# A change to a kernel

A Trainium2 kernel in raw Bass. Each change is traced through the code before it is run; then its result is given, and at the end why.

## The inputs

From the reference program:

~~~python
D_MODEL = 1024
BATCH = 1
SEQ = 1024
DEPTH = 1
D_MIX = D_MODEL
D_HGRN = D_MIX // 2
D_CONV = D_MIX - D_HGRN
HGRN_HEAD_DIM = 128
HGRN_HEADS = D_HGRN // HGRN_HEAD_DIM
CHUNK = 64
CONV_WIDTH = 31
CONV_PAD = CONV_WIDTH // 2
N_IN = 5 * D_HGRN + 2 * D_CONV
PEER_HEADS = 8
PEER_KEYS = 128
PEER_EXPERTS = PEER_KEYS * PEER_KEYS
PEER_TOPK = 16
PEER_DKEY = 256
PEER_HALF = PEER_DKEY // 2
PEER_BLOCK = 128
EPS = 1e-6
kernel_name = 'hgrn2_conformer_peer_hybrid_encoder'
_drawn_inputs = setup_inputs
def setup_inputs(seed: int = 0) -> dict:
    key = jax.random.key(seed)
    ks = jax.random.split(key, 24)
    nrm = jax.random.normal
    f32 = jnp.float32
    Dm = D_MODEL
    return {
        'x': nrm(ks[0], (BATCH, SEQ, Dm), f32),
        'c': nrm(ks[1], (BATCH, Dm), f32),
        'ada_w': nrm(ks[2], (DEPTH, Dm, 6 * Dm), f32) * (0.5 * Dm ** -0.5),
        'ada_b': nrm(ks[3], (DEPTH, 6 * Dm), f32) * 0.02,
        'norm_mix_g': 1.0 + 0.05 * nrm(ks[4], (DEPTH, Dm), f32),
        'w_in': nrm(ks[5], (DEPTH, Dm, N_IN), f32) * Dm ** -0.5,
        'lb_gamma_fwd': 0.1 * nrm(ks[6], (DEPTH + 1, D_HGRN), f32),
        'lb_gamma_bwd': 0.1 * nrm(ks[7], (DEPTH + 1, D_HGRN), f32),
        'hgrn_norm_g': 1.0 + 0.05 * nrm(ks[8], (DEPTH, D_HGRN), f32),
        'conv_w': nrm(ks[9], (DEPTH, CONV_WIDTH, D_CONV), f32) * CONV_WIDTH ** -0.5,
        'conv_b': 0.02 * nrm(ks[10], (DEPTH, D_CONV), f32),
        'conv_ln_g': 1.0 + 0.05 * nrm(ks[11], (DEPTH, D_CONV), f32),
        'conv_ln_b': 0.02 * nrm(ks[12], (DEPTH, D_CONV), f32),
        'w_out': nrm(ks[13], (DEPTH, D_MIX, Dm), f32) * D_MIX ** -0.5,
        'norm_ffn_g': 1.0 + 0.05 * nrm(ks[14], (DEPTH, Dm), f32),
        'peer_wq': nrm(ks[15], (DEPTH, Dm, PEER_HEADS * PEER_DKEY), f32) * Dm ** -0.5,
        'peer_keys1': nrm(ks[16], (DEPTH, PEER_KEYS, PEER_HALF), f32) * PEER_HALF ** -0.5,
        'peer_keys2': nrm(ks[17], (DEPTH, PEER_KEYS, PEER_HALF), f32) * PEER_HALF ** -0.5,
        'peer_u': nrm(ks[18], (DEPTH, PEER_EXPERTS, Dm), f32) * Dm ** -0.5,
        'peer_v': nrm(ks[19], (DEPTH, PEER_EXPERTS, Dm), f32),
        'final_ada_w': nrm(ks[20], (Dm, 2 * Dm), f32) * (0.5 * Dm ** -0.5),
        'final_ada_b': 0.02 * nrm(ks[21], (2 * Dm,), f32),
        'final_norm_g': 1.0 + 0.05 * nrm(ks[22], (Dm,), f32),
    }
def setup_inputs(seed=0):
    import zlib
    import numpy as np
    out = dict(_drawn_inputs(seed))
    spreads = {}
    factors = {'norm_mix_g': 2.798,
     'lb_gamma_fwd': 8.0,
     'lb_gamma_bwd': 8.0,
     'hgrn_norm_g': 3.813,
     'conv_b': 16.163,
     'conv_ln_g': 11.946,
     'conv_ln_b': 29.683,
     'norm_ffn_g': 3.073}
    for name, (base, spread) in spreads.items():
        noise = np.random.default_rng([zlib.crc32(name.encode()), seed]).standard_normal(out[name].shape)
        drawn = base * np.exp(spread * noise) if base else spread * noise
        out[name] = __import__('jax').numpy.asarray(drawn.astype(out[name].dtype))
    for name, factor in factors.items():
        out[name] = (out[name] * factor).astype(out[name].dtype)
    return out
~~~

## The kernel

This version passes the check below. Parts that the changes do not touch are left out, as marked.

~~~python
from contextlib import ExitStack
import numpy as np
import concourse.bass as bass
from concourse import mybir
F32 = mybir.dt.float32
BF16 = mybir.dt.bfloat16
F32R = mybir.dt.float32r
U32 = mybir.dt.uint32
I32 = mybir.dt.int32
ALU = mybir.AluOpType
ACT = mybir.ActivationFunctionType
AX = mybir.AxisListType
P = 128
T = 1024
D = 1024
DC = D // P
HALF = 512
HEADS = 4
CHUNK = 64
NCH = T // CHUNK
CONV_W = 31
PAD = CONV_W // 2
CONV_C = 4
DCONV = CONV_C * P
PROJ_HEAD = 5
TILES = [("sig", 0), ("glu", 0), ("sig", 1), ("glu", 1), ("ff", 0), ("fb", 0), ("sig", 2), ("glu", 2),
         ("q", 0), ("v", 0), ("sig", 3), ("glu", 3), ("q", 1), ("v", 1), ("ff", 1), ("fb", 1),
         ("g", 0), ("q", 2), ("ff", 2), ("fb", 2), ("v", 2), ("g", 1), ("ff", 3), ("fb", 3),
         ("q", 3), ("g", 2), ("v", 3), ("g", 3)]
# ... lines 30 to 35 stand in the diff
NB = T // P
WT = 32
EPS = 1e-6
LOWEST = -3.0e38
COL = {}
_at = 0
for _name, _n in (("mod_b", 64), ("g_mix", 8), ("g_ffn", 8), ("g_fin", 8), ("c", 8), ("g_hgrn", 4),
                  ("conv_b", 4), ("ln_g", 4), ("ln_b", 4), ("gam_f", 8), ("gam_b", 8),
                  ("conv_w", 4 * CONV_W)):
    COL[_name] = (_at, _at + _n)
    _at += _n
NCOL = _at
KB = 1024
BASE = 16512
R0 = BASE
F0 = BASE + 128 * KB
C0 = F0 + 72 * KB
CB = 7 * KB
class Mem:
    pass
def two(ap):
    return ap.rearrange("p (h t) -> p h t", h=2)
def rev(ap, back):
    return ap[:, ::-1] if back else ap
def by_half(ap):
    return ap.rearrange("p v (h c) -> p v h c", h=2)
def of_halves(ps):
    return ps[:, 0:HALF].rearrange("p (c v h r) -> p v h c r", c=DC // 2, v=2, h=2)[:, :, :, :, 0]
def constants(nc, m, io, sem):
    dma = sem("cols_in")
    with nc.Block() as block:
        @block.sync
        def _(sp):
            sp.dma_start(m.cols[:, :], io["cols"]).then_inc(dma, 16)
            sp.dma_start(m.keysT[:, :, :], io["keysT"]).then_inc(dma, 16)
            sp.wait_ge(dma, 32)
        @block.gpsimd
        def _(pool):
            pool.memset(m.ones[:, :], 1.0)
            pool.memset(m.eps[:, :], EPS)
            pool.memset(m.ident[:, :], 0.0)
            pool.iota(m.iota[:, :], [[1, KEYS]], base=0, channel_multiplier=0,
                      allow_small_or_imprecise_dtypes=True)
            pool.memset(m.mask[:, :, :], 1)
            pool.drain()
            pool.affine_select(out=m.ident[:, :], in_=m.ident[:, :], compare_op=ALU.not_equal, fill=1.0,
                               base=0, pattern=[[-1, P]], channel_multiplier=1)
            for back in range(2):
                sg = -1 if back else 1
                pool.affine_select(out=m.mask[:, back, :], in_=m.mask[:, back, :], compare_op=ALU.is_ge,
                                   fill=0, base=0, pattern=[[sg, P]], channel_multiplier=-sg)
            pool.drain()
            pool.memset(m.mask[0:CHUNK, :, CHUNK:P], 0)
            pool.memset(m.mask[CHUNK:P, :, 0:CHUNK], 0)
            pool.drain()
            pool.tensor_copy(m.turn[:, :], m.ident[:, :])
            pool.drain()
def step1(nc, m, io, sem):
    at = m.at
    x = at("s1_x", [P, DC, T], F32, F0)
    ada = at("s1_ada", [P, 2, DC, D], F32, R0 + 64 * KB)
    rows = at("s1_rows", [P, HALF], F32, F0 + 62 * KB)
    sq = at("s1_sq", [P, 2, T], F32, F0 + 32 * KB)
    r = at("s1_r", [P, T], F32, F0 + 48 * KB)
    raw = at("s1_raw", [P, 2, T], F32, F0 + 40 * KB)
    lbt = at("s1_lbt", [P, 8, HEADS], F32, F0 + 61 * KB)
    col = m.col
    ctx = ExitStack()
    with ctx:
# ... lines 105 to 121 left out
        def _(sp):
# ... lines 123 to 128 left out
            for n in range(2):
                sp.dma_start(raw[:, n, :], io["w_in"][n].rearrange("p k m -> p (k m)")).then_inc(w_in[n], 16)
# ... lines 131 to 135 left out
        def _(act):
# ... lines 137 to 148 left out
            for n in range(2):
                act.wait_ge(w_in[n], 16)
                act.activation(m.w_hi[n][:, :, :].rearrange("p k m -> p (k m)"), raw[:, n, :], ACT.Copy)\
# ... lines 152 to 156 left out
        def _(pool):
            for n in range(2):
                pool.wait_ge(w_rounded, n + 1)
                flat = [x[n][:, :, :].rearrange("p k m -> p (k m)") for x in (m.w_lo, m.w_hi)]
                pool.tensor_tensor(flat[0], raw[:, n, :], flat[1].bitcast(F32), ALU.subtract).then_inc(w_split, 1)
# ... lines 162 to 194 left out
        def _(dve):
# ... lines 196 to 200 left out
            for d in range(2):
                for l in range(2):
                    dve.tensor_tensor(lbt[:, 2 * d + l, :], gam[:, d, l, :], lbt[:, 4 + d, :], ALU.subtract)
# ... lines 204 to 227 left out
            def remainder(k):
                dve.wait_ge(hi_ready, k + 1)
                dve.tensor_tensor(m.hn_lo[:, :, k, :], two(x[:, k, :]), m.hn_hi[:, :, k, :].bitcast(F32), ALU.subtract)\
                   .then_inc(lo_ready, 1)
            for k in range(DC):
                dve.tensor_scalar(x[:, k, :], x[:, k, :], m.mods[:, 1, k:k + 1],
                                  m.mods[:, 0, k:k + 1], ALU.mult, ALU.add).then_inc(y_ready, 1)
                if k >= 2:
                    remainder(k - 2)
            for k in range(DC - 2, DC):
                remainder(k)
def raw_weights(m, name, raw_at):
    return [m.at(f"{name}_raw{s}", [P, DC, P], F32, raw_at + s * 4 * KB) for s in range(2)]
class Weights:
    def __init__(self, m, sem, name, raw):
        self.raw = raw
        self.hi, self.lo = m.w_hi, m.w_lo
        self.arrived = [sem(f"{name}_arrived{s}") for s in range(2)]
        self.rounded, self.split, self.used = sem(f"{name}_rounded"), sem(f"{name}_split"), sem(f"{name}_used")
    def begin(self, pe):
        for s in range(2):
            pe.sem_inc(self.arrived[s], 16)
        for count, start in ((self.rounded, 2), (self.split, 4), (self.used, 2)):
            pe.sem_inc(count, start)
    def load(self, sp, pair, s, src):
        sp.wait_ge(self.split, pair * 2 + s + 1)
        sp.dma_start(self.raw[s][:, :, :], src).then_inc(self.arrived[s], 16)
    def round(self, act, pair, s):
        act.wait_ge(self.arrived[s], pair * 16 + 16)
        act.wait_ge(self.used, pair * 2 + s + 1)
        act.activation(self.hi[s][:, :, :], self.raw[s][:, :, :], ACT.Copy).then_inc(self.rounded, 1)
    def remainder(self, pool, pair, s):
        pool.wait_ge(self.rounded, pair * 2 + s + 1)
        pool.tensor_tensor(self.lo[s][:, :, :], self.raw[s][:, :, :], self.hi[s][:, :, :].bitcast(F32),
                           ALU.subtract).then_inc(self.split, 1)
    def ready(self, pe, pair, s):
        pe.wait_ge(self.split, pair * 2 + s + 3)
# ... lines 265 to 284 left out
def scan_of(m, dve, d, h):
# ... lines 286 to 292 left out
    dve.tensor_tensor(chunks(m.head.qr[d][:, :]), b, spread(mid), ALU.subtract)
    dve.tensor_tensor(chunks(m.head.ku[d][:, :]), spread(last), b, ALU.subtract)
    return dve.drain()
def front(nc, m, io, sem):
    at, col = m.at, m.col
    hd = m.head
    W = 4 * KB
    f = [F0 + n * W for n in range(18)]
    e = R0 + 80 * KB
    low, kk, q, vT, o = hd.low, hd.kk, hd.q, hd.vT, hd.o
    qe, ku, qr, kr = hd.qe, hd.ku, hd.qr, hd.kr
    acc = at("s2_acc", [P, CONV_C, T], F32, e)
    hp = at("s2_hp", [P, T + 2 * PAD], F32, e + 16 * KB)
    work = at("s2_work", [P, T], F32, e + 21 * KB)
    rows2 = at("s2_rows2", [P, HALF], F32, e + 29 * KB)
    rows4 = at("s2_rows4", [P, D], F32, e + 40 * KB)
    conv_sq = [at(f"s2_sq{s}", [P, T], F32, (f[7], e + 40 * KB)[s]) for s in range(2)]
    abuf = at("s2_abuf", [P, T], F32, f[6])
    sig = at("s2_sig", [P, T], F32, f[7])
    ada = at("s2_ada", [P, 6, D], F32, f[8])
    state = [at(f"s3_state{d}", [P, NCH, P], F32, e + 8 * KB * d) for d in range(2)]
    st = [at(f"s3_st{d}", [P, NB, P], F32, e + 16 * KB + W * d) for d in range(2)]
    kt = [at(f"s3_kt{d}", [P, NB, P], F32, e + 24 * KB + W * d) for d in range(2)]
    sq = at("s3_sq", [P, T], F32, e + 24 * KB)
    r = at("s3_r", [P, T], F32, e + 40 * KB)
    g = at("s3_g", [P, T], F32, f[6])
    vtok = at("s3_vtok", [P, NB, P], F32, f[7])
    dec = m.dec
    ctx = ExitStack()
    with ctx:
        w = Weights(m, sem, "s2w", m.front_raw)
        ps = m.ps
        po = ctx.enter_context(nc.psum_tensor("s2_po", [P, T], F32))
        pv = ctx.enter_context(nc.psum_tensor("s2_pv", [P, T], F32))
        pm = [pv[:, b * HALF:(b + 1) * HALF] for b in range(2)]
        sig_ready, a_ready, glu_done, evac = sem("s2_sig_r"), sem("s2_a_r"), sem("s2_glu"), sem("s2_evac")
        conv_done, mu_ready, d_ready, conv_sq_ready, conv_sq_used = (sem(f"s2_{n}") for n in ("conv", "mu", "d", "sqr", "squ"))
        var_ready, var_taken, conv_root, xr, conv_stored = (sem(f"s2_{n}") for n in ("var", "vart", "root", "xr", "out"))
        ada_in = [sem(f"s2_ada_in{s}") for s in range(6)]
        ada_used, mod_ready, mod_taken, zeroed = sem("s2_adau"), sem("s2_mod"), sem("s2_modt"), sem("s2_zeroed")
        row_ready, row_taken, reset_ready = sem("s2_row_r"), sem("s2_row_t"), sem("s2_reset")
        st_zero, state_zero = sem("s3_st_zero"), sem("s3_state_zero")
        k_ready = [sem(f"s3_k_r{d}") for d in range(2)]
        log_ready = [sem(f"s3_log{d}") for d in range(2)]
        prep = [sem(f"s3_prep{d}") for d in range(2)]
        powers = [sem(f"s3_pow{d}") for d in range(2)]
        ku_power = [sem(f"s3_kup{d}") for d in range(2)]
        ku_ready = [sem(f"s3_ku_r{d}") for d in range(2)]
        factors = [sem(f"s3_fac{d}") for d in range(2)]
        q_ready, v_ready, g_ready = sem("s3_q_r"), sem("s3_v_r"), sem("s3_g_r")
        v_turned, vtok_ready = sem("s3_vturn"), sem("s3_vtok_r")
        pm_ready = [sem(f"s3_pm_r{s}") for s in range(2)]
        pm_used = [sem(f"s3_pm_u{s}") for s in range(2)]
        o_ready, o_copied, sq_ready = sem("s3_o_r"), sem("s3_o_c"), sem("s3_sq_r")
        mix_hi, lo_pool, lo_dve, mixed = sem("s3_mix_hi"), sem("s3_lo_pool"), sem("s3_lo_dve"), sem("s3_mixed")
        mix_in = [sem(f"s3_mix_in{i}") for i in range(2 * HEADS - 1)]
        next_in = sem("s3_next_in")
        root, done, stored = sem("s3_root"), sem("s3_done"), sem("s3_stored")
        block = ctx.enter_context(nc.Block())
        def allowed(quad, d):
            t0 = quad // 2 * CHUNK + (quad % 2 * 32 if d == 0 else 0)
            t1 = quad // 2 * CHUNK + (CHUNK if d == 0 else quad % 2 * 32 + 32)
            return slice(32 * quad, 32 * quad + 32), t0, t1
        def place(part, d, odd, i):
            first = odd if d == 0 else 1 - odd
            n = 4 * part + 2 * i + first
            return n, (NCH - 1 - n if d else n)
        def row_items(k):
            return [(v, v, k) for v in range(6)]
        FROM_DRAM = [HEADS + c for c in range(CONV_C)] + list(range(HEADS - 1))
# ... lines 363 to 368 stand in the diff
        def _(sp):
            for n in range(2, NT):
                k = n - ADA_AT
                if 0 <= k < DC:
                    if k:
                        sp.wait_ge(ada_used, k)
# ... lines 375 to 381 stand in the diff
            for i, k in enumerate(FROM_DRAM):
                if k < HEADS:
                    sp.wait_ge(stored, 16 * (k + 1))
                sp.dma_start(raw[i][:, :], m.mix[k]).then_inc(mix_in[i], 16)
            sp.wait_ge(o_ready, HEADS)
            for i in range(2):
                sp.dma_start(next_x[:, i, :], io["xT"][i]).then_inc(next_in, 16)
                sp.dma_start(next_w[i][:, :, :], io["w_out"][2 + i]).then_inc(next_in, 16)
            sp.wait_ge(next_in, 64)
        @block.gpsimd
        def _(pool):
            for n in range(2, 4):
                w.remainder(pool, n // 2, n % 2)
            pool.memset(hd.reset[:, :], 1.0)
# ... lines 396 to 402 stand in the diff
                pool.memset(st[d][:, :, :], 0.0)
            pool.drain().then_inc(st_zero, 1)
            pool.wait_ge(conv_stored, 16 * CONV_C)
            for d in range(2):
                pool.memset(state[d][:, 0, :], 0.0)
            pool.drain().then_inc(state_zero, 1)
            for n in range(20, NT + 2):
                w.remainder(pool, n // 2, n % 2)
            for i, k in enumerate(FROM_DRAM):
                if i % 2 == 0:
                    pool.wait_ge(mix_hi, i + 1)
                    pool.tensor_tensor(m.hn_lo[:, :, k, :], two(raw[i][:, :]), m.hn_hi[:, :, k, :].bitcast(F32),
                                       ALU.subtract).then_inc(lo_pool, 1)
        @block.tensor
# ... lines 417 to 423 stand in the diff
                        pe.wait_ge(glu_done, 1)
                    else:
                        pe.wait_ge(evac, n - 2)
                mm = project(pe, ps[n % 2], w.hi[n % 2], w.lo[n % 2], m.hn_hi, m.hn_lo, ks)
                if DC - 1 in ks:
                    mm.then_inc(w.used, 1)
            def project_tiles(*tiles):
                for kind, h in tiles:
                    project_part(tile_of(kind, h), range(DC))
            def ada_rows(k):
                for s in range(6):
                    pe.wait_ge(ada_in[s], 16 * (k + 1))
                for h in range(2):
                    for v in range(4):
                        pe.matmul(po[32 * v:32 * v + 1, h * HALF:(h + 1) * HALF], m.cact[:, k:k + 1],
                                  ada[:, v, h * HALF:(h + 1) * HALF], start=(k == 0), stop=(k == DC - 1))
                for v in range(2):
                    for h in range(2):
                        part = 32 * (2 * v + h)
                        mm = pe.matmul(pv[part:part + 1, 0:HALF], m.cact[:, k:k + 1],
                                       ada[:, 4 + v, h * HALF:(h + 1) * HALF], start=(k == 0), stop=(k == DC - 1))
                mm.then_inc(ada_used, 1)
            def columns():
                pe.wait_ge(row_taken, 1)
                for c in range(DC):
                    pe.transpose(po[:, c * P:(c + 1) * P], rows4[:, c * P:(c + 1) * P], m.ident[:, :])
                for c in range(DC // 2):
                    pe.transpose(pv[:, c * P:(c + 1) * P], rows2[:, c * P:(c + 1) * P], m.ident[:, :])
                pe.drain().then_inc(mod_ready, 1)
            def means(cs):
                for c in cs:
                    pe.wait_ge(conv_done, c + 1)
                    for h in range(2):
                        pe.matmul(po[:, h * HALF:(h + 1) * HALF], m.ones[:, :],
                                  acc[:, c, h * HALF:(h + 1) * HALF], start=(c == 0), stop=(c == CONV_C - 1))
            def recurrence(h):
                count = [0, 0]
                def batch(i, make):
                    b = i % 2
                    if 9 * h + count[b]:
                        pe.wait_ge(pm_used[b], 9 * h + count[b])
                    count[b] += 1
                    for j in range(4):
                        mm = make(pm[b][:, j * P:(j + 1) * P], j)
                    mm.then_inc(pm_ready[b], 1)
                pe.wait_ge(v_ready, h + 1)
                if h:
                    pe.wait_ge(o_copied, h)
                    pe.wait_ge(sq_ready, h)
                else:
                    pe.wait_ge(d_ready, CONV_C)
                for b in range(NB):
                    mm = pe.transpose(po[:, b * P:(b + 1) * P], vT[:, b * P:(b + 1) * P], m.ident[:, :])
                mm.then_inc(v_turned, 1)
                if not h:
                    pe.wait_ge(var_taken, 1)
                for d in range(2):
                    pe.wait_ge(ku_ready[d], h + 1)
                    for half in range(2):
                        batch(half, lambda out, j: pe.transpose(
                            out, ku[d][:, (4 * half + j) * P:(4 * half + j + 1) * P], m.ident[:, :]))
                for d in range(2):
                    pe.wait_ge(factors[d], h + 1)
                    for half in range(2):
                        def scores(out, j):
                            c = (4 * half + j) * P
                            for quad in range(4):
                                rows, t0, t1 = allowed(quad, d)
                                mm = pe.matmul(out[rows, t0:t1], kr[d][:, c + 32 * quad:c + 32 * quad + 32],
                                               qr[d][:, c + t0:c + t1], start=True, stop=True)
                            return mm
                        batch(half, scores)
                if h == 1:
                    project_tiles(("v", 2))
                pe.wait_ge(vtok_ready, h + 1)
                inside = tile_of("g", h) if h else tile_of("ff", 2)
                for part in range(4):
                    for odd in range(2):
                        def products(out, j):
                            d = j // 2
                            n, c = place(part, d, odd, j % 2)
                            rows = slice(odd * CHUNK, (odd + 1) * CHUNK)
                            return pe.matmul(out, kt[d][rows, c // 2, :], vtok[rows, c // 2, :], start=True, stop=True)
                        batch(odd, products)
                    project_part(inside, range(2 * part, 2 * part + 2))
                for b in range(2):
                    pe.wait_ge(pm_used[b], 9 * h + 8)
                for b in range(NB):
                    c = slice(b * P, (b + 1) * P)
                    pe.matmul(po[:, c], vtok[:, b, :], st[0][:, b, :], start=True, stop=False)
                    pe.matmul(po[:, c], vtok[:, b, :], st[1][:, b, :], start=False, stop=False)
                    for n in (2 * b, 2 * b + 1):
                        t = slice(n * CHUNK, (n + 1) * CHUNK)
                        pe.matmul(po[:, t], state[0][:, n, :], qe[0][:, t], start=False, stop=False)
                        mm = pe.matmul(po[:, t], state[1][:, NCH - 1 - n, :], qe[1][:, t], start=False, stop=(n % 2 == 1))
                mm.then_inc(o_ready, 1)
            def sums(h):
                pe.wait_ge(sq_ready, h + 1)
                for b in range(2):
                    pe.matmul(pm[b], m.ones[:, :], sq[:, b * HALF:(b + 1) * HALF],
                              start=True, stop=True).then_inc(pm_ready[b], 1)
            w.begin(pe)
            pe.sem_inc(w.used, 2)
            for s in range(2):
                pe.sem_inc(w.arrived[s], 16)
            pe.wait_ge(zeroed, 1)
            for n in range(2, 16):
                project_part(n, range(DC))
                if 0 <= n - ADA_AT < DC:
                    ada_rows(n - ADA_AT)
                    if n - ADA_AT == DC - 1:
                        pe.drain().then_inc(row_ready, 1)
                if n == ADA_AT + DC:
                    columns()
            pe.wait_ge(mod_taken, 1)
            means(range(CONV_C - 1))
            project_tiles(("g", 0), ("q", 2))
            means((CONV_C - 1,))
            pe.drain().then_inc(mu_ready, 1)
            for c in range(CONV_C):
                pe.wait_ge(conv_sq_ready, c + 1)
                for h in range(2):
                    mm = pe.matmul(pv[:, h * HALF:(h + 1) * HALF], m.ones[:, :],
                                   conv_sq[c % 2][:, h * HALF:(h + 1) * HALF], start=(c == 0), stop=(c == CONV_C - 1))
                mm.then_inc(conv_sq_used, 1)
            pe.drain().then_inc(var_ready, 1)
            recurrence(0)
            project_tiles(("fb", 2))
            sums(0)
            recurrence(1)
            project_tiles(("ff", 3))
            sums(1)
            project_tiles(("fb", 3), ("q", 3))
            recurrence(2)
            project_tiles(("v", 3))
            sums(2)
            recurrence(3)
            def mix_part(k):
                for n in range(2):
# ... lines 563 to 569 stand in the diff
                    pe.wait_ge(lo_pool, i // 2 + 1)
                else:
                    pe.wait_ge(lo_dve, i // 2 + 1)
                mix_part(k)
                if i == 0:
                    sums(HEADS - 1)
            pe.wait_ge(lo_dve, len(FROM_DRAM) // 2 + 1)
            mix_part(HEADS - 1)
            pe.drain().then_inc(mixed, 1)
            pe.wait_ge(mixed, 1)
        @block.scalar
        def _(act):
            def round_tile(n):
                w.round(act, n // 2, n % 2)
            def sigmoid(c):
                act.wait_ge(w.used, tile_of("sig", c) + 3)
                if c:
                    act.wait_ge(glu_done, c)
                act.activation(sig[:, :], ps[0][:, :], ACT.Sigmoid).then_inc(sig_ready, 1)
                act.drain().then_inc(evac, 1)
            def linear(c):
                act.wait_ge(w.used, tile_of("glu", c) + 3)
                act.wait_ge(glu_done, c)
                act.activation(abuf[:, :], ps[1][:, :], ACT.Copy).then_inc(a_ready, 1)
                act.drain().then_inc(evac, 1)
            def forget(h, d):
                n = tile_of(("ff", "fb")[d], h)
                act.wait_ge(w.used, n + 3)
                if h:
                    act.wait_ge(factors[d], h)
                act.activation(low[d][:, :], ps[n % 2][:, :], ACT.Sigmoid)
                act.activation(kk[d][:, :], ps[n % 2][:, :], ACT.Sigmoid, scale=-1.0)
                act.drain().then_inc(k_ready[d], 1)
                act.sem_inc(evac, 1)
            def query(h):
                n = tile_of("q", h)
                act.wait_ge(w.used, n + 3)
                if h >= 2:
                    act.wait_ge(factors[1], h - 1)
                act.activation(q[h % 2][:, :], ps[n % 2][:, :], ACT.Silu)
                act.drain().then_inc(q_ready, 1)
                act.sem_inc(evac, 1)
            def value(h):
                n = tile_of("v", h)
                act.wait_ge(w.used, n + 3)
                if h:
                    act.wait_ge(v_turned, h)
                act.activation(vT[:, :], ps[n % 2][:, :], ACT.Copy)
                act.drain().then_inc(v_ready, 1)
                act.sem_inc(evac, 1)
            def keep_value():
                n = tile_of("v", 1)
                act.wait_ge(w.used, n + 3)
                act.activation(o[:, :], ps[n % 2][:, :], ACT.Copy)
                act.drain().then_inc(evac, 1)
            def kept_value():
                act.wait_ge(v_turned, 1)
                act.activation(vT[:, :], o[:, :], ACT.Copy)
                act.drain().then_inc(v_ready, 1)
            def gate(h):
                n = tile_of("g", h)
                act.wait_ge(w.used, n + 3)
                if h:
                    act.wait_ge(done, h)
                else:
                    act.wait_ge(glu_done, CONV_C)
                act.activation(g[:, :], ps[n % 2][:, :], ACT.Silu)
                act.drain().then_inc(g_ready, 1)
# ... lines 638 to 739 left out
            round_tile(19)
            conv_norm()
            for h in range(HEADS):
                nxt = h + 1 < HEADS
                if h and nxt:
                    for d in range(2):
                        forget(h + 1, d)
                        round_tile(tile_of(("ff", "fb")[d], h + 1) + 2)
                    if h > 1:
                        query(h + 1)
                        round_tile(tile_of("q", h + 1) + 2)
                keys_turned(h)
                if h:
                    act.wait_ge(done, h)
                    act.dma_start(m.mix[h - 1], o[:, :]).then_inc(stored, 16)
                if not h:
                    conv_out()
                    kept_value()
                elif h == 1:
                    value(2)
                    round_tile(tile_of("v", 2) + 2)
                if nxt:
                    logs(h + 1)
                if h:
                    gate(h)
                    round_tile(tile_of("g", h) + 2)
                if not nxt:
                    act.wait_ge(w.used, NT + 2)
                    for i, k in enumerate(FROM_DRAM):
                        act.wait_ge(mix_in[i], 16)
                        act.activation(m.hn_hi[:, :, k, :], two(raw[i][:, :]), ACT.Copy).then_inc(mix_hi, 1)
                square_of(h)
                if nxt:
                    power(h + 1, 0)
                    if h == 2:
                        value(3)
                        round_tile(tile_of("v", 3) + 2)
                    power(h + 1, 1)
                root_of(h)
            act.wait_ge(done, HEADS)
            act.activation(m.hn_hi[:, :, HEADS - 1, :], two(o[:, :]), ACT.Copy).then_inc(mix_hi, 1)
            act.wait_ge(stored, 16 * (HEADS - 1))
        @block.vector
        def _(dve):
            cw = m.cols[:, COL["conv_w"][0]:COL["conv_w"][1]].rearrange("p (c k) -> p c k", c=CONV_C)
            bias = m.cols[:, COL["conv_b"][0]:COL["conv_b"][1]]
            def prepare(h):
                for d in range(2):
                    dve.wait_ge(k_ready[d], h + 1)
                    dve.tensor_scalar(kk[d][:, :], kk[d][:, :], m.omlb[:, d, h:h + 1], None, ALU.mult)
                    if h:
                        dve.wait_ge(o_ready, h)
                    dve.wait_ge(log_ready[d], h + 1)
                    scan_of(m, dve, d, h).then_inc(prep[d], 1)
            def scale(h):
                dve.wait_ge(q_ready, h + 1)
                for d in range(2):
                    dve.wait_ge(ku_power[d], h + 1)
                    dve.tensor_tensor(ku[d][:, :], ku[d][:, :], kk[d][:, :], ALU.mult).then_inc(ku_ready[d], 1)
                    dve.wait_ge(powers[d], h + 1)
                    dve.tensor_tensor(kr[d][:, :], kr[d][:, :], kk[d][:, :], ALU.mult)
                    dve.tensor_tensor(qr[d][:, :], qr[d][:, :], q[h % 2][:, :], ALU.mult)
                    dve.tensor_tensor(qe[d][:, :], qe[d][:, :], q[h % 2][:, :], ALU.mult)
                    dve.drain().then_inc(factors[d], 1)
            def gated(c):
                dve.wait_ge(sig_ready, c + 1)
                if c:
                    dve.wait_ge(a_ready, c)
# ... lines 808 to 815 stand in the diff
                        dst = work[:, :] if k < CONV_W - 1 else acc[:, c, :]
                        dve.scalar_tensor_tensor(dst, hp[:, k:k + T], cw[:, c, k:k + 1], work[:, :], ALU.mult, ALU.add)
                    done_now = dve.drain()
                if CONV_W - 1 in ks:
                    done_now.then_inc(conv_done, 1)
            def modulation():
                mod_b = col("mod_b")[:, 2 * DC:].rearrange("p (v k) -> p v k", v=6)
                dve.wait_ge(mod_ready, 1)
                dve.tensor_tensor(m.mods[:, 2:6, :], po[:, :].rearrange("p (c v r) -> p v c r", c=DC, v=4)[:, :, :, 0],
                                  mod_b[:, 0:4, :], ALU.add)
                dve.tensor_tensor(by_half(m.mods[:, 6:8, :]), of_halves(pv), by_half(mod_b[:, 4:6, :]), ALU.add)
                dve.drain().then_inc(mod_taken, 1)
                for v, gain in ((4, "g_ffn"), (7, "g_fin")):
                    dve.scalar_tensor_tensor(m.mods[:, v, :], m.mods[:, v, :], 1.0, col(gain), ALU.add, ALU.mult)
            def finish(h):
                dve.wait_ge(root, h + 1)
                dve.wait_ge(g_ready, h + 1)
                dve.tensor_tensor(o[:, :], o[:, :], r[:, :], ALU.mult)
                dve.drain()
                gain = COL["g_hgrn"][0] + h
                dve.scalar_tensor_tensor(o[:, :], o[:, :], m.cols[:, gain:gain + 1], g[:, :], ALU.mult, ALU.mult)
                dve.drain().then_inc(done, 1)
            dve.memset(po[:, :], 0.0)
            dve.memset(pv[:, :], 0.0).then_inc(zeroed, 1)
            dve.memset(hp[:, 0:PAD], 0.0)
            dve.memset(hp[:, PAD + T:T + 2 * PAD], 0.0)
            for c in range(CONV_C - 1):
                gated(c)
# ... lines 844 to 849 stand in the diff
            taps(CONV_C - 1, range(EARLY_TAPS))
            scale(0)
            taps(CONV_C - 1, range(EARLY_TAPS, CONV_W))
            dve.wait_ge(mu_ready, 1)
            for c in range(CONV_C):
                dve.scalar_tensor_tensor(acc[:, c, :], po[:, :], -1.0 / DCONV, acc[:, c, :], ALU.mult, ALU.add)\
                   .then_inc(d_ready, 1)
            dve.wait_ge(conv_root, 1)
            for c in range(CONV_C):
                dve.tensor_tensor(acc[:, c, :], acc[:, c, :], r[:, :], ALU.mult).then_inc(xr, 1)
            dve.wait_ge(st_zero, 1)
            for h in range(HEADS):
                if h:
                    scale(h)
                    finish(h - 1)
                for d in range(2):
                    for half in range(2):
                        dve.wait_ge(pm_ready[half], 9 * h + 3 + d)
                        for quad in range(4):
                            rows, t0, t1 = allowed(quad, d)
                            mask = m.mask[rows, d:d + 1, t0:t1].broadcast_to([32, 4, t1 - t0])
                            dve.copy_predicated(st[d][rows, 4 * half:4 * half + 4, t0:t1], mask,
                                                pm[half][rows, :].rearrange("p (b t) -> p b t", b=4)[:, :, t0:t1])
                        dve.drain().then_inc(pm_used[half], 1)
                if not h:
                    dve.wait_ge(state_zero, 1)
                for part in range(4):
                    for odd in range(2):
                        dve.wait_ge(pm_ready[odd], 9 * h + 5 + part)
                    for j in range(4):
                        for d in range(2):
                            n = 4 * part + j
                            c = NCH - 1 - n if d else n
                            if n < NCH - 1:
                                slot = 2 * d + j // 2
                                dve.scalar_tensor_tensor(state[d][:, n + 1, :], state[d][:, n, :], dec[:, d, c:c + 1],
                                                         pm[c % 2][:, slot * P:(slot + 1) * P], ALU.mult, ALU.add)
                        dve.drain()
                    for odd in range(2):
                        dve.drain().then_inc(pm_used[odd], 1)
                if h + 1 == HEADS:
                    for i, k in enumerate(FROM_DRAM):
                        if i % 2:
                            dve.wait_ge(mix_hi, i + 1)
                            dve.tensor_tensor(m.hn_lo[:, :, k, :], two(raw[i][:, :]), m.hn_hi[:, :, k, :].bitcast(F32),
                                              ALU.subtract).then_inc(lo_dve, 1)
                dve.wait_ge(o_ready, h + 1)
                if h:
                    dve.wait_ge(stored, 16 * h)
                else:
                    dve.wait_ge(v_ready, 2)
                dve.tensor_copy(o[:, :], po[:, :])
                dve.drain().then_inc(o_copied, 1)
                if h + 1 < HEADS:
                    prepare(h + 1)
            finish(HEADS - 1)
            dve.wait_ge(mix_hi, len(FROM_DRAM) + 1)
            dve.tensor_tensor(m.hn_lo[:, :, HEADS - 1, :], two(o[:, :]), m.hn_hi[:, :, HEADS - 1, :].bitcast(F32),
                              ALU.subtract).then_inc(lo_dve, 1)
def step4(nc, m, io, sem):
    at = m.at
    h1 = at("s4_h1", [P, DC, T], F32, F0)
    x = m.next_x
    sq = at("s4_sq", [P, 2, T], F32, F0 + 56 * KB)
    y = at("s4_y", [P, DC, T], F32, R0 + 80 * KB)
    r = at("s4_r", [P, T], F32, F0 + 64 * KB)
    ctx = ExitStack()
    with ctx:
# ... lines 918 to 926 left out
        def _(sp):
            for k in range(2, DC):
                if k >= 4:
                    w.load(sp, k // 2, k % 2, io["w_out"][k])
                sp.wait_ge(h1_ready, k - 1)
                sp.dma_start(x[:, k % 2, :], io["xT"][k]).then_inc(x_in[k % 2], 16)
            for s in range(2):
                w.load(sp, DC // 2, s, io["wq"][s])
# ... lines 935 to 958 left out
        def _(pool):
            for k in range(2, DC + 2):
                w.remainder(pool, k // 2, k % 2)
        @block.tensor
        def _(pe):
# ... lines 964 to 971 left out
            for s in range(2):
                pe.sem_inc(w.arrived[s], 16)
                pe.sem_inc(x_in[s], 16)
            for k in range(2, DC):
                w.ready(pe, k // 2, k % 2)
                pe.wait_ge(h1_ready, k - 1)
                project(pe, ps[k % 2], w.hi[k % 2], w.lo[k % 2], m.hn_hi, m.hn_lo).then_inc(w.used, 1)
# ... lines 979 to 983 left out
            for s in range(2):
                w.ready(pe, DC // 2, s)
            for k in range(DC):
                pe.wait_ge(y_lo, k + 1)
                for s in range(2):
                    project(pe, ps_q[s], w.hi[s], w.lo[s], m.hn_hi, m.hn_lo, (k,), (0,))
            pe.drain()
        @block.vector
        def _(dve):
# ... lines 993 to 998 left out
            def remainder(k):
                dve.wait_ge(y_hi, k + 1)
                dve.scalar_tensor_tensor(m.hn_lo[:, :, k, :], two(y[:, k, :]), m.mods[:, 3, k:k + 1],
                                         m.hn_hi[:, :, k, :].bitcast(F32), ALU.add, ALU.subtract).then_inc(y_lo, 1)
            for k in range(DC):
                dve.scalar_tensor_tensor(y[:, k, :], h1[:, k, :], m.mods[:, 4, k:k + 1], r[:, :], ALU.mult, ALU.mult)\
                   .then_inc(xn_ready, 1)
                if k >= 2:
                    remainder(k - 2)
            for k in range(DC - 2, DC):
                remainder(k)
def step5(nc, m, io, sem):
# ... lines 1011 to 1014 left out
    with ctx:
# ... lines 1016 to 1022 left out
        def _(sp):
            with sp.Fori(1, PH) as h:
                for s in range(2):
                    w.load(sp, h, s, io["wq"][bass.ds(h * 2 + s, 1)].rearrange("a p k m -> p (a k) m"))
        @block.gpsimd
        def _(pool):
            with pool.Fori(1, PH) as h:
                for s in range(2):
                    w.remainder(pool, h, s)
# ... lines 1032 to 1039 left out
        def _(pe):
# ... lines 1041 to 1045 left out
            with pe.Fori(1, PH) as h:
                for s in range(2):
                    w.ready(pe, h, s)
                    pe.wait_ge(q_ready, h * 2 + s + 1)
                    project(pe, ps[s], w.hi[s], w.lo[s], m.hn_hi, m.hn_lo, halves=(0,)).then_inc(w.used, 1)
# ... lines 1051 to 1199 left out
def step6(nc, m, io, sem):
# ... lines 1201 to 1256 left out
    with ctx:
# ... lines 1258 to 1260 left out
        py = ctx.enter_context(nc.psum_tensor("s6_py", [P, D], F32))
# ... lines 1262 to 1518 left out
        def _(act):
# ... lines 1520 to 1589 left out
            for i, (b, src) in enumerate(((3, pu[:, :, :].rearrange("p a t -> p (a t)")),
                                          (2, pw[:, :, :].rearrange("p a t -> p (a t)")), (1, py[:, :]))):
                act.wait_ge(h_turned, i + 1)
                act.activation(hB[:, b, :], src, ACT.Copy).then_inc(h_kept, 1)
# ... lines 1594 to 1650 left out
        def _(dve):
# ... lines 1652 to 1658 left out
            def places(i):
                pk = m.picks[i % MADE_PICKS]
                flat = pk.place[:, :, :].rearrange("p h j -> p (h j)")
                dve.tensor_tensor(weights(i), pk.best[:, :, :], pk.best[:, :, 0:1].broadcast_to([P, PH, TOPK]), ALU.subtract)
# ... lines 1663 to 1688 left out
                dve.tensor_tensor(halff[1][:, :], p, x, ALU.subtract)
# ... lines 1690 to 1737 left out
            def take_picks(a):
# ... lines 1739 to 1745 left out
                dve.tensor_tensor(rest[:, 0, :], pt[:, 2, :], wT[0][:, :], ALU.subtract)
# ... lines 1747 to 1749 left out
                dve.tensor_tensor(rest[:, 1, :], rest[:, 0, :], wT[1][:, :], ALU.subtract)
# ... lines 1751 to 1902 left out
        def sem(name):
            sems.append(nc.alloc_semaphore(name))
            return sems[-1]
# ... lines 1906 to 1950 left out
~~~

## The check

Each version is built for the chip and then run in the instruction-level simulator with its race detector on. The run must end, and the outputs must be finite and agree with the reference within bounds. A version can fail by a data race, a semaphore race, a deadlock, NaN or inf, wrong values, a read of memory that it has not written, or a refusal by the build. The simulator fills memory that was never written with NaN and refuses most reads of bytes that still belong to an earlier tile.

## Change 1, to the kernel above

~~~diff
--- before.py
+++ after.py
@@ -30,6 +30,9 @@
 NT = len(TILES)
 ADA_AT = 2
 EARLY_TAPS = 10
+SPLIT_AT = {(0, 4): 4, (0, 15): 5, (0, 26): 6, (1, 3): 7, (1, 14): 8, (1, 24): 9, (2, 2): 10, (2, 13): 11, (2, 24): 12,
+            (3, 2): 14, (3, 13): 15}
+BY_DVE = range(4, 16)
 PH = 8
 KEYS = 128
 TOPK = 16
@@ -363,6 +366,12 @@
         raw = [at(f"s3_mix{i}", [P, T], F32, f[n]) for i, n in enumerate((0, 1, 2, 3, 4, 5, 9))]
         next_w = m.next_w = [at(f"s3_next_w{i}", [P, DC, P], F32, f[12 + i]) for i in range(2)]
         next_x = m.next_x = at("s3_next_x", [P, 2, T], F32, f[10])
+        split_dve = sem("s2_split_dve")
+        def wait_split(engine, n):
+            if n in BY_DVE:
+                engine.wait_ge(split_dve, n - BY_DVE.start + 1)
+            else:
+                engine.wait_ge(w.split, n + 3 - (len(BY_DVE) if n >= BY_DVE.stop else 0))
         def tile_of(kind, h):
             return TILES.index((kind, h))
         @block.sync
@@ -375,7 +384,8 @@
                     for s in range(6):
                         sp.dma_start(ada[:, s, :], io["ada"][2 + s][:, k, :]).then_inc(ada_in[s], 16)
                 src = io["w_in"][n + 2] if n + 2 < NT else io["w_out"][n + 2 - NT]
-                w.load(sp, (n + 2) // 2, n % 2, src)
+                wait_split(sp, n)
+                sp.dma_start(w.raw[n % 2][:, :, :], src).then_inc(w.arrived[n % 2], 16)
             sp.wait_ge(conv_stored, 16 * CONV_C)
             for b in range(2):
                 sp.wait_ge(pm_ready[b], 9 * (HEADS - 1) + 4)
@@ -396,7 +406,7 @@
             pool.drain()
             pool.memset(hd.reset[:, 0::CHUNK], 0.0)
             pool.drain().then_inc(reset_ready, 1)
-            for n in range(4, 20):
+            for n in range(16, 20):
                 w.remainder(pool, n // 2, n % 2)
             pool.wait_ge(conv_done, CONV_C)
             for d in range(2):
@@ -417,7 +427,7 @@
         def _(pe):
             def project_part(n, ks):
                 if 0 in ks:
-                    w.ready(pe, n // 2, n % 2)
+                    wait_split(pe, n)
                     if n == 2:
                         pe.wait_ge(evac, 1)
                     elif n == 3:
@@ -563,7 +573,7 @@
                     mm = project(pe, ps[n], w.hi[n], w.lo[n], m.hn_hi, m.hn_lo, (k,), first=FROM_DRAM[0], last=HEADS - 1)
                 return mm
             for n in range(2):
-                w.ready(pe, NT // 2, n)
+                wait_split(pe, NT + n)
             pe.wait_ge(evac, NT - 1)
             for i, k in enumerate(FROM_DRAM):
                 if i % 2 == 0:
@@ -808,8 +818,14 @@
                 src = abuf if c else ps[1]
                 dve.tensor_tensor(hp[:, PAD:PAD + T], src[:, :], sig[:, :], ALU.mult).then_inc(glu_done, 1)
                 dve.drain()
+            def remainder(n):
+                dve.wait_ge(w.rounded, n + 1)
+                dve.tensor_tensor(w.lo[n % 2][:, :, :], w.raw[n % 2][:, :, :], w.hi[n % 2][:, :, :].bitcast(F32),
+                                  ALU.subtract).then_inc(split_dve, 1)
             def taps(c, ks):
                 for k in ks:
+                    if (c, k) in SPLIT_AT:
+                        remainder(SPLIT_AT[c, k])
                     if k == 0:
                         dve.tensor_scalar(work[:, :], hp[:, 0:T], cw[:, c, 0:1], bias[:, c:c + 1], ALU.mult, ALU.add)
                     else:
@@ -844,6 +860,7 @@
                 taps(c, range(CONV_W))
             dve.wait_ge(reset_ready, 1)
             dve.wait_ge(ada_used, DC)
+            remainder(13)
             prepare(0)
             gated(CONV_C - 1)
             modulation()
~~~

### Trace

**Step 1. The diff, hunk by hunk.**
- Globals: `SPLIT_AT` maps (channel group, tap) to a tile number; `BY_DVE = range(4, 16)`, length 12.
- `split_dve` semaphore and `wait_split(engine, n)`, which picks a semaphore and value per tile.
- SP: `w.load` becomes `wait_split(sp, n)` plus the same DMA into `w.raw[n % 2]`, incrementing `w.arrived[n % 2]`.
- Pool: the loop `range(4, 20)` becomes `range(16, 20)`.
- PE: both `w.ready` calls become `wait_split`.
- DVE: new `remainder(n)`, writing `w.lo[n % 2]` from raw and hi; called inside `taps`.
- DVE: `remainder(13)` before `prepare(0)`.

**Step 2. Is each tile split exactly once, in rising order?**
Pool does 2 and 3, then 16 to 19, then `range(20, NT + 2)`, which is 20 to 29 with NT = 28. DVE runs `taps` for c = 0, 1, 2 over all 31 taps: tiles 4, 5, 6 at c=0; 7, 8, 9 at c=1; 10, 11, 12 at c=2. Then comes the explicit 13. `taps(3, range(10))` contains k=2, tile 14; `taps(3, range(10, 31))` contains k=13, tile 15. That is 4 to 15, each once, rising, which is what `n - BY_DVE.start + 1` counts.

**Step 3. Do the semaphore values match?**
`w.begin` gives `split` 4. Pool's tile 2 makes 5 and tile 3 makes 6; `wait_split` asks n + 3 = 5 and 6. Tile 16 is Pool's third, making 7; the wait asks 16 + 3 - 12 = 7. Tile 29 is the sixteenth, making 20; the wait asks 29 + 3 - 12 = 20. PE's final waits for 28 and 29 ask 19 and 20. Tile 4 asks `split_dve` 1, tile 15 asks 12. SP's old load for tile n+2 asked `(n + 2)//2 * 2 + n % 2 + 1` = n + 3, the same event as remainder n. The counts agree.

**Step 4. Can a buffer be overwritten while in use, now that DVE is the reader and writer?**
Raw: load n+2 overwrites `raw[n % 2]`, read by round n and remainder n. SP waits for remainder n, which itself waited on `w.rounded`, n + 1, so round n is done too.
Hi: round n+2 waits for `arrived`, reached only after load n+2, hence after remainder n has read hi; and for `used` ≥ n + 3, which is tile n's matmuls.
Lo: remainder n+2 waits `rounded` n + 3, which follows that `used` wait.
Handover at 4: remainder 4 follows round 4, which follows tile 2's matmuls (`used` ≥ 5), which followed Pool's remainder 2. Handover at 16: Pool waits `rounded` 17, which follows load 16, which waits `split_dve` 11, remainder 14 by DVE. Every pair is ordered. The increment sits on the DVE instruction itself, and the Trainium skill's PSUM page says that an engine-attached update fires on completion.

**Step 5. Semaphore races.**
`split_dve` has one incrementing queue, DVE, which the skill describes as strict FIFO. `split` keeps the PE start and Pool, as before, with fewer Pool increments. `arrived[s]` is incremented by load n+2 only after load n of that slot was consumed through round and remainder. DVE's new waits on `rounded` name totals that need PE's 2 plus every ACT increment through n. No wait can be met by another mix.

**Step 6. Legality and same-engine neighbours.**
The operands are [P, 8, 128] SBUF tensors at one partition start, so the two-input quadrant warning does not apply. The types match the existing Pool instruction, and DVE already writes `m.hn_lo` with the same raw minus `.bitcast(F32)` form. In `taps`, each tap ends with `dve.drain()`, the loop body's last line; the remainder enters after that drain, and touches neither `work`, `hp` nor `acc`. A tap after it reads `work` already drained. `remainder` is defined before `taps` is called. The one extra semaphore is allocated through `sem`; the total over steps cannot be formed from the printed lines.

**Step 7. Does DVE, now in the weight chain, close a cycle in the first group?**
`gated(0)` needs tile 0 and 1 results only. Remainder 4 at (0,4): round 4 needs tile 2, which needs Pool's split and `evac` 1 from `sigmoid(0)`. Remainder 5: tile 3 needs `glu_done` 1, already given. Remainder 6 at (0,26): round 6 needs tile 4, which needs remainder 4 and `evac` 2, `sigmoid(1)`, whose wait is `glu_done` 1. Closed: nothing refers to a later DVE instruction.

**Step 8. Middle groups.**
`gated(1)` needs `sigmoid(1)` and `linear(1)`, tiles 2 and 3. Remainder 7: tile 5, needing remainder 5 and `evac` 3. Remainder 8: tile 6, needing `evac` 4, `forget(0, 0)`, which has no DVE wait at h=0. Remainder 9: tile 7, `evac` 5. `gated(2)` needs `sigmoid(2)` and `linear(2)`, waiting `glu_done` 2, given by `gated(1)`. Remainders 10, 11, 12 need tiles 8, 9, 10, whose `evac` waits are 6, 7, 8; `query(0)` has no DVE wait. SP's `ada_used` waits refer to PE rows after earlier tiles, and PE needs no tile for them that DVE has not split. Consistent.

**Step 9. Around `prepare(0)`.**
Remainder 13 needs round 13, so tile 11: remainder 11, `evac` 9 (`value(0)`), and before it `columns()`, which waits `row_taken`. `linear(3)` and `sigmoid(3)` wait `glu_done` 3, given by `gated(2)`. The open question: does ACT, before round 13, wait on `prep` for the head-0 powers? Lines 638 to 739 are left out, so its order there is unseen. In the printed part, each evacuation is followed by the round of tile + 2, so round 13 would follow `linear(3)`; and `gated(3)`, right after `prepare(0)`, wants tile 10's `sigmoid(3)`. Placing 13 ahead of `prepare(0)` is safe if ACT rounds 13 before the powers. Nothing printed contradicts that.

**Step 10. The tail, 14 and 15 around `scale(0)`.**
Remainder 14 at (3,2) needs tile 12: remainder 12 and `evac` 10, `sigmoid(3)`. `scale(0)` then needs ACT's powers for head 0. `forget(1, 0)` and `forget(1, 1)` wait `factors` 1, so ACT must already have put those powers ahead of them, and rounds 16 and 17 need tiles 14 and 15. Round 17 before the powers would block, since remainder 15 comes after `scale(0)`; the printed pattern puts it past the powers. Remainder 15 itself needs tile 13: remainder 13 and `evac` 11, `linear(3)`. PE's tile 15 is waited on by nothing that `scale(0)` needs. Closed on the printed lines.

**Step 11. Pool's removed work.**
Pool still waits `conv_done` 4 before clearing `st`, after remainder 19. Tile 17 needs `evac` 15, and before it `mod_taken` and `means(range(3))`, which needs conv counts of the first three groups; none of it waits for `st_zero`.

**Step 12. Weighing.**
The counts, buffer orders and operands close. The remaining risk is a cycle through ACT's unseen order, chiefly round 13 against the head-0 powers. The riskiest new access is DVE's read of `w.raw[n % 2]` against the next load, closed by `wait_split(sp, n)`. The forecast is a pass, with a deadlock as the main alternative.

Verdict before the run: it passes the check (chance of passing: 82 in 100).

### Result

The version passed the check. It also gave the right result on a Trainium2 chip.

## Why change 1 passed

A near version failed with a semaphore race:

~~~text
SemaphoreRace: DVE (I-3601) increments semaphore 103:s2w_split from 6 to 7 and is not ordered after PE (I-812)'s wait for it >= 6, which can be met by Pool (I-683) (incremented it to 6) and also by this update: on hardware the wait may pass after either.
~~~

From that version to this one (the hunks that bear on the fault; 3 others are left out):

~~~diff
--- before.py
+++ after.py
@@ -33,4 +33,5 @@
 SPLIT_AT = {(0, 4): 4, (0, 15): 5, (0, 26): 6, (1, 3): 7, (1, 14): 8, (1, 24): 9, (2, 2): 10, (2, 13): 11, (2, 24): 12,
             (3, 2): 14, (3, 13): 15}
+BY_DVE = range(4, 16)
 PH = 8
 KEYS = 128
@@ -366,4 +367,10 @@
         next_w = m.next_w = [at(f"s3_next_w{i}", [P, DC, P], F32, f[12 + i]) for i in range(2)]
         next_x = m.next_x = at("s3_next_x", [P, 2, T], F32, f[10])
+        split_dve = sem("s2_split_dve")
+        def wait_split(engine, n):
+            if n in BY_DVE:
+                engine.wait_ge(split_dve, n - BY_DVE.start + 1)
+            else:
+                engine.wait_ge(w.split, n + 3 - (len(BY_DVE) if n >= BY_DVE.stop else 0))
         def tile_of(kind, h):
             return TILES.index((kind, h))
@@ -420,5 +428,5 @@
             def project_part(n, ks):
                 if 0 in ks:
-                    w.ready(pe, n // 2, n % 2)
+                    wait_split(pe, n)
                     if n == 2:
                         pe.wait_ge(evac, 1)
@@ -811,9 +819,12 @@
                 dve.tensor_tensor(hp[:, PAD:PAD + T], src[:, :], sig[:, :], ALU.mult).then_inc(glu_done, 1)
                 dve.drain()
+            def remainder(n):
+                dve.wait_ge(w.rounded, n + 1)
+                dve.tensor_tensor(w.lo[n % 2][:, :, :], w.raw[n % 2][:, :, :], w.hi[n % 2][:, :, :].bitcast(F32),
+                                  ALU.subtract).then_inc(split_dve, 1)
             def taps(c, ks):
                 for k in ks:
                     if (c, k) in SPLIT_AT:
-                        n = SPLIT_AT[c, k]
-                        w.remainder(dve, n // 2, n % 2)
+                        remainder(SPLIT_AT[c, k])
                     if k == 0:
                         dve.tensor_scalar(work[:, :], hp[:, 0:T], cw[:, c, 0:1], bias[:, c:c + 1], ALU.mult, ALU.add)
~~~

The likeliest break was the count that says a weight tile's low part is written. The near version split tile 4 with `w.remainder(dve, n // 2, n % 2)`, which increments `w.split`, Pool's count.

Tile 3's matmuls wait for `split` >= 6. Pool's remainder 3 takes it to 6 and DVE's remainder 4 to 7. Remainder 4 waits for `rounded` 5. Round 4 needs load 4, which waited for remainder 2, and `used` 5, which tile 2's matmuls give. None of these needs remainder 3 or PE's wait for tile 3. DVE could therefore supply the sixth count while Pool still writes `w.lo[1]`. That is the message's DVE increment "from 6 to 7", not ordered after PE's wait for >= 6. The rule is that an increment that a wait did not count, but by which the wait can also be met, must be ordered after the wait or after the increments that the wait counted.

Here `.then_inc(split_dve, 1)` gives DVE its own count, and `wait_split` sends tiles 4 to 15 there. Pool's next `split` increment, 6 to 7 for tile 16, follows `rounded` 17, hence `used` 17 and tile 14's matmuls. PE has passed tile 3's wait by then. In the kernel before the change, Pool's single in-order queue made all these increments after `w.begin`.

The trace in hindsight. Step 5 decided it: "`split_dve` has one incrementing queue, DVE". Step 3's arithmetic recounts: tile 16 asks 7, tile 29 asks 20, tile 15 asks 12. Step 4's chain through `rounded` 17 also orders Pool's return to `split` after PE's wait for 6, though step 5 never says so for that wait.

Steps 9 and 10 rested on left-out Scalar lines: where round 13 and round 17 stand against the head-0 powers was taken from the printed pattern of rounding tile + 2. The pass settles that no deadlock arises there, and that the added semaphore fits, which step 6 left open.

To carry over. When part of a tile sequence moves to a second engine, check whether both engines increment one count: an increment for a later tile, ordered neither after a wait for an earlier one nor after the increments which that wait counted, can meet that wait. A separate count per engine, with each wait's value recounted at both handovers, closes it.
